# Two-layer trunk: top-256 sparse attention, gated convolutions and RMS norms

A Trainium2 kernel in Tile, and a series of changes to it. Each change is traced through the code, then its result is given.

The kernel runs 2048 tokens of width 1024 in four chunks of 512. A first phase normalises the input, projects keys, queries, index scores, convolution inputs and gates, finds top-256 thresholds, in `select` for chunks 1 to 3, runs chunk 0's attention, and spills the results to DRAM tiles. The second phase then runs `out_even`, `norm_odd`, `odd` and `out_odd` per chunk, while `weave` interleaves the next chunk's `attend` and `conv` generators between the projections. Large matmuls multiply fp16 high and low halves in `mm3`; a weight is staged as fp32, scaled, split by ScalarE and GpSimd or VectorE, and cached in `w_dr`. Semaphores and slot waits come from tracked tile accesses, and `paced` adds ordering edges that carry no semaphore.

## The inputs

The reference program's inputs, by name, type and shape:

~~~text
x: float32 [1, 2048, 1024]
positions: int32 [1, 2048]
norm_g: float32 [2, 1024]
w_in_even: float32 [1, 1024, 3272]
w_out_even: float32 [1, 1024, 1024]
conv_b_w: float32 [1, 31, 512]
conv_b_bias: float32 [1, 512]
conv_ln_g: float32 [1, 512]
conv_ln_b: float32 [1, 512]
w_in_odd: float32 [1, 1024, 4096]
conv_c_w: float32 [1, 3, 1024]
w_out_odd: float32 [1, 1024, 1024]
final_g: float32 [1024]
~~~

## The kernel

This version passes the check below. Parts that the changes do not touch are left out, as marked.

~~~python
import math
from contextlib import ExitStack
from statistics import NormalDist
import numpy as np
import concourse.bass as bass
import concourse.tile as tile
from concourse import mybir
from concourse.masks import make_identity
from concourse._compat import with_exitstack
FP32 = mybir.dt.float32
F16 = mybir.dt.float16
BF16 = mybir.dt.bfloat16
I32 = mybir.dt.int32
AF = mybir.ActivationFunctionType
ALU = mybir.AluOpType
PSUM = bass.MemoryType.PSUM
DRAM = bass.MemoryType.DRAM
P = 128
S = 2048
D = 1024
KD = D // P
NB = S // P
CH = 512
NCH = S // CH
TT = CH // P
H = 8
HD = 64
CW = 512
NJ = CW // P
CK = 31
TOPK = 256
EPS = 1e-6
NEG = -1e30
FAR = -3e38
TINY = 2.0 ** -119
TARGET = 248.5
SLACK = 57.0
NCOUNT = 7
NCAND = 16
NWT = 2
LOOK = 2
ALONE = 2
ATR = 3.5
CE, CX, CN0, CNR, R0, R1, R2 = 1.5, 3.0, 1.0, 0.85, 1.65, 1.65, 2.45
ORDER = ('ggqgqg', 'ggqgqg', 'gggg', 'qq')
EX = 1
TQ, TP = 2, 4
NA, NB1, KE, LG = 9, 7, 2, 1
SX = 2.0 ** 5
SW = 2.0 ** 8
SQ = 2.0 ** 4
SM = 2.0 ** 4
SY = 2.0 ** 2
UN = 1.0 / (SX * SW)
WT = 256
T_K, T_QI, T_KI, T_Q, T_GLU, T_GA, T_GB, NTE = 0, 1, 2, 3, 5, 9, 11, 13
NTW = D // WT
OFF = {}
# ... lines 59 to 62 left out
NPAR = _n
TAB_INV, TAB_Z, TAB_G, TAB_IDX, NTAB = 0, 64, 64 + NB, 64 + 2 * NB, 64 + 2 * NB + 18
@with_exitstack
def trunk_kernel(ctx: ExitStack, tc: tile.TileContext, xT, pos, wE, woE, wO, woO, par, tab, outT):
    nc = tc.nc
    V, A, G, T, SP = nc.vector, nc.scalar, nc.gpsimd, nc.tensor, nc.sync
    PL0, STK = G, V
    PRI = None
    XG = (1, 3, 5, 7)
    XLV, STV, RPV = 1, 1, 0
    const = ctx.enter_context(tc.tile_pool(name="const", bufs=1))
    dram = ctx.enter_context(tc.tile_pool(name="dram", bufs=1, space=DRAM))
    par_sb = const.tile([P, NPAR], FP32, name="par_sb")
    tab_sb = const.tile([P, NTAB], FP32, name="tab_sb")
    def pr(name):
        a, b = OFF[name]
        return par_sb[:, a:b]
    id32 = const.tile([P, P], FP32, name="id32")
    id16 = const.tile([P, P], F16, name="id16")
    ones = const.tile([P, P], FP32, name="ones")
    inv512 = const.tile([P, P], FP32, name="inv512")
    wi = const.tile([P, NB, H], FP32, name="wi")
    bad = const.tile([P, NB], FP32, name="bad")
    cwt = const.tile([P, NJ, CK], FP32, name="cwt")
    zpad = const.tile([P, CK - 1], FP32, name="zpad")
    k_dr = dram.tile([P, 2, S], F16, name="k_dr")
    v_dr = dram.tile([P, NB, 2, HD], F16, name="v_dr")
    q_dr = [dram.tile([P, H, P], F16, name=f"q_dr{b}") for b in range(NB)]
    ga_dr = [dram.tile([P, 4, P], FP32, name=f"ga_dr{b}") for b in range(NB)]
    sc_dr = {b: dram.tile([P, (b + 1) * P], FP32, name=f"sc_dr{b}") for b in range(TT, NB)}
    mb_dr = {b: dram.tile([P, (b + 1) * P], BF16, name=f"mb_dr{b}") for b in range(2, NB)}
    cg_dr = [dram.tile([P, CK - 1 + S], FP32, name=f"cg_dr{j}") for j in range(NJ)]
    ma_dr = dram.tile([P, 2, 4, CH], F16, name="ma_dr")
    gb_dr = [dram.tile([P, NJ, CH], FP32, name=f"gb_dr{c}") for c in range(NCH)]
    mc_dr = dram.tile([P, 2, NJ, CH], F16, name="mc_dr")
    xs_dr = [dram.tile([P, 2, KD, CH], F16, name=f"xs_dr{c}") for c in range(NCH)]
    wp = ctx.enter_context(tc.tile_pool(name="wp", bufs=NWT))
    stg = ctx.enter_context(tc.tile_pool(name="stg", bufs=2))
    xp = ctx.enter_context(tc.tile_pool(name="xp", bufs=2))
    w_dr = {}
    URGENT = {(wE.tensor.name, t) for t in (T_K, T_QI, T_KI)}
    state = {"mm": None, "gate": None, "first": None, "scanned": False}
    def paced(ins):
        if state["gate"] is not None:
            tc.add_manual_dep(ins.ins, state["gate"].ins.name, mybir.DependencyInfo(mybir.DependencyClass.NoSync, mybir.DependencyReason.DATA), reason="pace")
    def drain(gen):
        for _ in gen:
            pass
    def weave(main, steps=99, *fills):
        owed = [0.0] * len(fills)
        for n, _ in enumerate(main):
            state["gate"] = state["mm"]
            for i, (gen, rate) in enumerate(fills):
                owed[i] += rate
                while owed[i] >= 1.0:
                    owed[i] -= 1.0
                    next(gen, None)
            state["gate"] = None
            if n + 1 == steps:
                break
    def newton_rsqrt(pool, a, shape, tag, steps=3):
        r = pool.tile(shape, FP32, name=f"{tag}_r")[:, 0:a.shape[1]]
        t = pool.tile(shape, FP32, name=f"{tag}_t")[:, 0:a.shape[1]]
        ri = r.bitcast(I32)
        V.tensor_scalar(out=ri, in0=a.bitcast(I32), scalar1=1, scalar2=None, op0=ALU.logical_shift_right)
        V.tensor_scalar(out=ri, in0=ri, scalar1=-1.0, scalar2=float(0x5F3759DF), op0=ALU.mult, op1=ALU.add)
        for _ in range(steps):
            V.tensor_tensor(out=t, in0=r, in1=r, op=ALU.mult)
            V.scalar_tensor_tensor(out=t, in0=t, scalar=-0.5, in1=a, op0=ALU.mult, op1=ALU.mult)
            V.scalar_tensor_tensor(out=r, in0=t, scalar=1.5, in1=r, op0=ALU.add, op1=ALU.mult)
        return r
    def row_rstd(pool, ps_pool, sq, inv_n, out_scale, n=TT):
        return spread(ps_pool, row_diag(pool, ps_pool, sq, inv_n, out_scale, n), n)
    def row_diag(pool, ps_pool, sq, inv_n, out_scale, n=TT):
        st = ps_pool.tile([P, CH], FP32, name="ps_m")
        for i in range(n):
            T.matmul(out=st[:, i:i + 1], lhsT=sq[:, i * P:(i + 1) * P], rhs=ones[:, 0:1], start=True, stop=True)
        a = pool.tile([P, TT], FP32, name="rs_a")[:, 0:n]
        V.tensor_scalar(out=a, in0=st[:, 0:n], scalar1=inv_n, scalar2=EPS, op0=ALU.mult, op1=ALU.add)
        r = newton_rsqrt(pool, a, [P, TT], "rs")[:, 0:n]
        dg = pool.tile([P, TT, P], FP32, name="rs_d", bufs=1)
# ... lines 144 to 146 left out
    def spread(ps_pool, dg, n=TT):
        rb = ps_pool.tile([P, CH], FP32, name="ps_m")
        paced(T.matmul(out=rb[:, 0:n * P], lhsT=ones, rhs=dg[:, 0:n, :].rearrange("p i t -> p (i t)"), start=True, stop=True))
        return rb
    def square_into(pool, acc, t, first, eng, tile=None):
        if first:
            A.activation(out=acc, in_=t, func=AF.Square)
            return
        s = tile() if tile else pool.tile([P, CH], FP32, name="sq", bufs=1)
        s = s[:, 0:t.shape[1]]
        A.activation(out=s, in_=t, func=AF.Square)
        paced(eng.tensor_tensor(out=acc, in0=acc, in1=s, op=ALU.add))
    def split(out_hi, out_lo, src, eng=V):
        A.copy(out=out_hi, in_=src)
        return eng.tensor_tensor(out=out_lo, in0=src, in1=out_hi, op=ALU.subtract)
    def mm3(out, sh, sl, mh, ml):
        for k in range(KD):
            T.matmul(out=out, lhsT=sh(k), rhs=mh(k), start=k == 0, stop=False)
            T.matmul(out=out, lhsT=sh(k), rhs=ml(k), start=False, stop=False)
            state["mm"] = T.matmul(out=out, lhsT=sl(k), rhs=mh(k), start=False, stop=k == KD - 1)
        if state["first"] is None:
            state["first"] = state["mm"]
    def weight(pool, stage_pool, src, t):
        key = (src.tensor.name, t)
        wt = pool.tile([P, 2, KD, WT], F16, name="wt")
# ... lines 172 to 174 left out
        w_dr[key] = dram.tile([P, 2, KD, WT], F16, name=f"w_{key[0]}_{t}")
        for q in range(4):
            ks = slice(2 * q, 2 * q + 2)
            st = stage_pool.tile([P, 2, WT], FP32, name="w_stage")
            SP.dma_start(out=st, in_=src[t, :, ks, :])
            if key in URGENT:
                A.activation(out=wt[:, 0, ks, :], in_=st, func=AF.Copy, scale=SW)
                paced(V.scalar_tensor_tensor(out=wt[:, 1, ks, :], in0=st, scalar=SW, in1=wt[:, 0, ks, :], op0=ALU.mult, op1=ALU.subtract))
            else:
                A.activation(out=st, in_=st, func=AF.Copy, scale=SW)
                A.copy(out=wt[:, 0, ks, :], in_=st)
                G.tensor_tensor(out=wt[:, 1, ks, :], in0=st, in1=wt[:, 0, ks, :], op=ALU.subtract)
        SP.dma_start(out=w_dr[key], in_=wt)
        return wt
    GATES = ((T_GB, 0), (T_GB, 1), (T_GA, 0), (T_GA, 1))
    def gates(c, units, chan, new):
        for first, t in units:
            wt = weight(wp, stg, wE, first + t)
            for z in range(2):
                ps = chan(wt, z)
                g = new()
                A.activation(out=g, in_=ps, func=AF.Silu, scale=UN)
                if first == T_GB:
                    SP.dma_start(out=gb_dr[c][:, 2 * t + z, :], in_=g)
                else:
                    for i in range(TT):
                        SP.dma_start(out=ga_dr[c * TT + i][:, 2 * t + z, :], in_=g[:, i * P:(i + 1) * P])
            yield
    def conv_norm(c, pool, aux, ps_pool, sink, sums=None):
        cv = pool.tile([P, NJ, CH], FP32, name="cv")
        s = pool.tile([P, CH], FP32, name="cn_s")
        cb, lng, lnb = pr("cb"), pr("lg"), pr("lb")
        for j in range(NJ):
            ci = pool.tile([P, CK - 1 + CH], FP32, name="cin")
# ... lines 209 to 222 left out
        mu = ps_pool.tile([P, CH], FP32, name="ps_m")
        T.matmul(out=mu, lhsT=inv512, rhs=s, start=True, stop=True)
        ssq = pool.tile([P, CH], FP32, name="cn_q")
# ... lines 226 to 233 left out
        for j in range(NJ):
# ... lines 235 to 237 left out
            th = pool.tile([P, CH], FP32, name="cn_s")
            A.activation(out=th, in_=x, func=AF.Tanh, scale=0.5)
            V.scalar_tensor_tensor(out=x, in0=th, scalar=1.0, in1=x, op0=ALU.add, op1=ALU.mult)
            gb = pool.tile([P, CH], FP32, name="cn_q")
# ... lines 242 to 245 left out
    def general(scs, get):
        bl = sorted(scs)
        nb, wmax = len(bl), (bl[-1] + 1) * P
        def small(name, dt=FP32):
            return get(name, TT, dt)[:, 0:nb]
        cur, tr, acc = small("cur", I32), small("try", I32), small("acc", I32)
# ... lines 252 to 255 left out
        def count(th, out, op):
            for n, b in enumerate(bl):
                junk = get("junk", wmax, BF16)
                V.tensor_scalar(out=junk[:, 0:(b + 1) * P], in0=scs[b], scalar1=th[:, n:n + 1], scalar2=0.0, op0=op, op1=ALU.add, accum_out=out[:, n:n + 1])
        def keep(data):
            V.tensor_scalar(out=acc, in0=cnt, scalar1=float(TOPK), scalar2=None, op0=ALU.is_ge)
            V.copy_predicated(out=cur, mask=acc, data=data)
# ... lines 263 to 271 left out
        for n, b in enumerate(bl):
            W = (b + 1) * P
# ... lines 274 to 281 left out
    LSC = HD ** -0.5 / (SQ * SQ)
    SEG, SSEG = 1024, 512
    def attention(blocks, tiles, scores, context, vv, eng, look, sink):
        group = tiles["av"]
        def begin(b):
            W = (b + 1) * P
            qs = tiles["qs"]()
            SP.dma_start(out=qs, in_=q_dr[b])
            mb = tiles["mb"]()[:, 0:W]
            if b < 2:
                G.memset(mb, 0.0)
                G.affine_select(out=mb[:, b * P:W], in_=mb[:, b * P:W], pattern=[[-1, P]], compare_op=ALU.is_ge, fill=NEG, base=0, channel_multiplier=1)
            else:
                SP.dma_start(out=mb, in_=mb_dr[b])
            return {"b": b, "qs": qs, "mb": mb, "ss": tiles["ss"]()}
        def weights_of(blk, h):
            b, mb = blk["b"], blk["mb"]
            W = (b + 1) * P
# ... lines 300 to 319 left out
            return parts
        def values_of(blk, h, parts):
            b, i = blk["b"], h % group
            if i == 0:
                state["av"] = context()
            if h == 0:
                blk["an"] = tiles["a"]()
                blk["ga"] = tiles["ga"]()
                SP.dma_start(out=blk["ga"], in_=ga_dr[b])
            av, an = state["av"], blk["an"]
            for kt, hi, lo in parts:
                if b < TT:
                    T.matmul(out=av, lhsT=hi, rhs=vv[:, kt, 0, :], start=kt == 0, stop=False)
                    T.matmul(out=av, lhsT=hi, rhs=vv[:, kt, 1, :], start=False, stop=False)
                    T.matmul(out=av, lhsT=lo, rhs=vv[:, kt, 0, :], start=False, stop=kt == b)
                    continue
                order = ((hi, 2 * HD), (lo, HD)) if kt == 0 else ((lo, HD), (hi, 2 * HD))
                for n, (p, w) in enumerate(order):
                    ins = T.matmul(out=av[:, i, 0:w], lhsT=p, rhs=vv[:, kt].rearrange("p a d -> p (a d)")[:, 0:w], start=kt + n == 0, stop=kt == b and n == 1)
                    if kt + n == 0:
                        paced(ins)
            if b < TT:
                A.copy(out=an[:, h, :], in_=av)
            elif i == group - 1:
                part = an[:, h - i:h + 1, :]
                A.copy(out=part, in_=av[:, :, 0:HD])
                V.tensor_tensor(out=part, in0=av[:, :, HD:2 * HD], in1=part, op=ALU.add)
        def end(blk):
            b, an, ss = blk["b"], blk["an"], blk["ss"]
            ns = -(-(b + 1) * P // SSEG)
            rc = tiles["rc"]()
            if ns > 1:
                V.tensor_reduce(out=rc, in_=ss[:, :, 0:ns], axis=mybir.AxisListType.X, op=ALU.add)
                V.reciprocal(out=rc, in_=rc)
            else:
                V.reciprocal(out=rc, in_=ss[:, :, 0])
            V.tensor_scalar(out=rc, in0=rc, scalar1=SM / SQ, scalar2=None, op0=ALU.mult)
            V.tensor_tensor(out=an, in0=an, in1=rc.rearrange("p (h o) -> p h o", o=1).broadcast_to([P, H, HD]), op=ALU.mult)
            tp = tiles["tp"]()
            af = an.rearrange("p h d -> p (h d)")
            for n in range(4):
                T.transpose(out=tp[:, n, :], in_=af[:, n * P:(n + 1) * P], identity=id32)
            at2 = tiles["a2"]()
            V.tensor_tensor(out=at2, in0=tp, in1=blk["ga"], op=ALU.mult)
            sink(b, at2)
        waiting = []
        def retire():
            blk, h, parts = waiting.pop(0)
            values_of(blk, h, parts)
            if h == H - 1:
                end(blk)
        for b in blocks:
            blk = begin(b)
            for h in range(H):
                waiting.append((blk, h, weights_of(blk, h)))
                if len(waiting) > look:
                    retire()
# ... lines 377 to 380 left out
    with ExitStack() as es:
        csp = es.enter_context(tc.tile_pool(name="csp", bufs=1))
        e1 = es.enter_context(tc.tile_pool(name="e1", bufs=2))
        p0 = es.enter_context(tc.tile_pool(name="p0", bufs=2))
        cvp = es.enter_context(tc.tile_pool(name="cvp", bufs=1))
        at0 = es.enter_context(tc.tile_pool(name="at0", bufs=2))
        tk = es.enter_context(tc.tile_pool(name="tk", bufs=2))
        scp = es.enter_context(tc.tile_pool(name="scp", bufs=1))
        ps_p = es.enter_context(tc.tile_pool(name="ps_p", bufs=2, space=PSUM))
        ps_i = es.enter_context(tc.tile_pool(name="ps_i", bufs=2, space=PSUM))
        ps_t = es.enter_context(tc.tile_pool(name="ps_t", bufs=1, space=PSUM))
        ps_m = es.enter_context(tc.tile_pool(name="ps_m", bufs=1, space=PSUM))
        cos1 = csp.tile([P, NB, 32], FP32, name="cos1")
        sin1 = csp.tile([P, NB, 32], FP32, name="sin1")
        ki = csp.tile([P, 2, S], F16, name="ki")
        tiny = csp.tile([P, S], FP32, name="tiny")
        def load_x(c, k, t):
            SP.dma_start(out=t, in_=xT[k * P:(k + 1) * P, c * CH:(c + 1) * CH])
            return t
        def x_tile(c, k):
            t = p0.tile([P, CH], FP32, name="x_in", bufs=2)
            return load_x(c, k, t)
        def stats(c, held=None):
            eng = V if c <= STV else G
            acc = p0.tile([P, CH], FP32, name="ssum", bufs=1)
            for k in range(KD):
                x = held[k] if held else x_tile(c, k)
                square_into(p0, acc, x, k == 0, eng, (lambda: e1.tile([P, CH], FP32, name="th")) if c <= 1 else None)
            return acc
        def normalize(c, acc):
            g0 = pr("g0")
            rb = row_rstd(p0, ps_m, acc, 1.0 / D, SX)
            xh = xp.tile([P, KD, CH], F16, name="xh")
            xl = xp.tile([P, KD, CH], F16, name="xl")
# ... lines 415 to 421 left out
        def first_normalize(c, acc, held):
            g0 = pr("g0")
            rb = row_rstd(p0, ps_m, acc, 1.0 / D, SX)
            xh = xp.tile([P, KD, CH], F16, name="xh")
            xl = xp.tile([P, KD, CH], F16, name="xl")
            state["gate"] = state["rstd"]
            if c == 0:
                state["rstd0"] = state["rstd"]
            def then(ins):
                paced(ins)
                state["gate"] = ins
            def lo(k):
                if k in XG:
                    G.tensor_tensor(out=xl[:, k, :], in0=held[k], in1=xh[:, k, :], op=ALU.subtract)
                else:
                    then(V.tensor_tensor(out=xl[:, k, :], in0=held[k], in1=xh[:, k, :], op=ALU.subtract))
# ... lines 438 to 448 left out
        def reload(c):
            xh = xp.tile([P, KD, CH], F16, name="xh")
            xl = xp.tile([P, KD, CH], F16, name="xl")
            for k in range(0, KD, 4):
                SP.dma_start(out=xh[:, k:k + 4, :], in_=xs_dr[c][:, 0, k:k + 4])
                SP.dma_start(out=xl[:, k:k + 4, :], in_=xs_dr[c][:, 1, k:k + 4])
            return xh, xl
        def setup():
            make_identity(nc, id32)
            V.tensor_copy(out=id16, in_=id32)
            V.memset(ones, 1.0)
            V.memset(inv512, 1.0 / CW)
            V.memset(bad, 0.0)
# ... lines 462 to 468 left out
        def angles(posi):
            posf = p0.tile([P, NB], FP32, name="posf", bufs=1)
# ... lines 471 to 480 left out
            av = [e1.tile([P, 1024], FP32, name="relu").rearrange("p (n b f) -> p n b f", n=2, f=32) for _ in range(2)]
# ... lines 482 to 504 left out
        def first_natural(t, wt, xs, sink):
            ps = [ps_p.tile([P, 2, WT], FP32, name="ps_p")[:, 0, :] for _ in range(2)]
            wide = ps_i.tile([P, 2, 2, WT], FP32, name="ps_i")
# ... lines 508 to 514 left out
            for pair in range(2):
                u = e1.tile([P, 2, 4, HD], FP32, name="u")
# ... lines 517 to 520 left out
        def natural(t, c, xs, n, sink):
# ... lines 522 to 524 left out
            for pair in range(2):
                ps = ps_p.tile([P, 2, WT], FP32, name="ps_p")
# ... lines 527 to 530 left out
                u = e1.tile([P, 2, 4, HD], FP32, name="u")
# ... lines 532 to 534 left out
        def rope(u, b, nh):
            rot = e1.tile([P, 2, 4, HD], FP32, name="rot")
            tm = e1.tile([P, 2, 4, HD], FP32, name="rope_t", bufs=1)
# ... lines 538 to 549 left out
        def stacks(rot, h0, nh, stk, at):
            for z in range(2):
                A.copy(out=stk[:, z, at:at + nh, 0, :], in_=rot[:, z, h0:h0 + nh, :])
                STK.tensor_tensor(out=stk[:, z, at:at + nh, 1, :], in0=rot[:, z, h0:h0 + nh, :], in1=stk[:, z, at:at + nh, 0, :], op=ALU.subtract)
        def twice(rot, h, stk, at):
            for z in range(2):
                r = rot[:, z, h:h + 1, :].broadcast_to([P, 2, HD])
                A.copy(out=stk[:, z, at, :, :], in_=r)
                V.tensor_tensor(out=stk[:, z, at + 1, :, :], in0=r, in1=stk[:, z, at, :, :], op=ALU.subtract)
        def turn(stk):
            tp = ps_t.tile([P, 2, 4, P], F16, name="ps_t")
            sv = stk.rearrange("p z h a d -> p z h (a d)")
            for z in range(2):
                for h in range(4):
                    T.transpose(out=tp[:, z, h, :], in_=sv[:, z, h, :], identity=id16)
            return tp.rearrange("p z h t -> p h z t")
        def turn_into(out, stk, at, n):
            for z in range(2):
                SP.dma_start_transpose(out=out[:, :, z, :], in_=stk[:, z, at:at + n].rearrange("p h a d -> p (h a d)"))
        def new_stk():
            return e1.tile([P, 2, 4, 2, HD], F16, name="stk")
        def project(c, xs):
            qst = csp.tile([P, H, CH], F16, name="qst")
            def tok(pair):
                return slice(pair * 2 * P, (pair + 1) * 2 * P)
            def qdst(pair, h0, n):
                return qst[:, h0:h0 + n, tok(pair)].rearrange("p h (z t) -> p h z t", z=2)
            def sink_k(c, pair, u):
                b = c * TT + 2 * pair
                rot = rope(u, b, 4)
                vs = e1.tile([P, 2, 2, HD], F16, name="vs", bufs=1)
# ... lines 581 to 585 left out
                kst = e1.tile([P, 2, 2, P], F16, name="kst", bufs=1)
# ... lines 587 to 623 left out
        def queries(c, xs):
            for gi in range(2):
                def sink_q(c, pair, u):
# ... lines 627 to 630 left out
                    qs = e1.tile([P, 2, 4, P], F16, name="qs", bufs=1)
# ... lines 632 to 639 left out
        def index(c, qst, blocks):
            scs = {}
            first = cvp.tile([P, NJ, CH], FP32, name="cv") if c == 0 else None
            for i in blocks:
                b = c * TT + i
                W = (b + 1) * P
                if c == 0:
                    sc = first[:, i, 0:W]
                else:
                    sc = scp.tile([P, W], FP32, name=f"sc{i}", padded_shape=[P, (NB - TT + i + 1) * P])
                sm = tk.tile([P, 2], FP32, name=f"sm{i}")
                for sgi, s0 in enumerate(range(0, W, 1024)):
                    w = min(1024, W - s0)
                    for h in range(H):
                        ps = ps_i.tile([P, 1024], FP32, name="ps_i")
# ... lines 655 to 658 left out
                        rl = e1.tile([P, 1024], FP32, name="relu")
# ... lines 660 to 666 left out
        def best16(out, x):
            V.max(out=out[:, 0:8], in_=x)
            V.match_replace(out=x, in_to_replace=out[:, 0:8], in_values=x, imm_value=FAR)
            V.max(out=out[:, 8:16], in_=x)
        def select(c, scs):
            bl = sorted(scs)
            nb, b0 = len(bl), bl[0]
            def small(name, dt=FP32, bufs=2):
                return tk.tile([P, 2], dt, name=name, bufs=bufs)[:, 0:nb]
            mu, sg, sq = small("t_mu"), small("t_sg"), small("t_sq")
            for n, b in enumerate(bl):
                sc, sm, W = scs[b]
                junk = tk.tile([P, S], BF16, name="junk", bufs=1)
                A.activation(out=junk[:, 0:W], in_=sc, func=AF.Square, accum_out=sq[:, n:n + 1])
                if W > 1024:
                    V.tensor_scalar(out=mu[:, n:n + 1], in0=sm[:, 0:1], scalar1=sm[:, 1:2], scalar2=1.0 / W, op0=ALU.add, op1=ALU.mult)
                else:
                    V.tensor_scalar(out=mu[:, n:n + 1], in0=sm[:, 0:1], scalar1=1.0 / W, scalar2=None, op0=ALU.mult)
                V.tensor_scalar(out=sq[:, n:n + 1], in0=sq[:, n:n + 1], scalar1=1.0 / W, scalar2=None, op0=ALU.mult)
                G.affine_select(out=sc[:, b * P:W], in_=sc[:, b * P:W], pattern=[[-1, P]], compare_op=ALU.is_ge, fill=FAR, base=0, channel_multiplier=1)
                SP.dma_start(out=sc_dr[b], in_=sc)
            t = small("t_1")
            V.tensor_tensor(out=t, in0=mu, in1=mu, op=ALU.mult)
            V.tensor_tensor(out=sq, in0=sq, in1=t, op=ALU.subtract)
            V.tensor_scalar(out=sq, in0=sq, scalar1=1e-30, scalar2=None, op0=ALU.max)
            rs = newton_rsqrt(tk, sq, [P, nb], "vr", 2)
            V.tensor_tensor(out=sg, in0=sq, in1=rs, op=ALU.mult)
            wc = small("t_wc")
            for n, b in enumerate(bl):
                V.memset(wc[:, n:n + 1], 0.5 * scs[b][2] - TARGET)
            x = small("t_x", bufs=4)
            V.tensor_tensor(out=x, in0=sg, in1=tab_sb[:, TAB_Z + b0:TAB_Z + b0 + nb], op=ALU.mult)
            V.tensor_tensor(out=x, in0=x, in1=mu, op=ALU.add)
            g0, gmin = small("t_g0"), small("t_gmin")
            V.tensor_tensor(out=g0, in0=sg, in1=tab_sb[:, TAB_G + b0:TAB_G + b0 + nb], op=ALU.mult)
            V.tensor_scalar(out=gmin, in0=g0, scalar1=0.1, scalar2=None, op0=ALU.mult)
            xl, dl = None, None
            for it in range(NCOUNT):
                cn, d, t, xn = small("t_cn"), small("t_d", bufs=4), small("t_1"), small("t_x", bufs=4)
                for n, b in enumerate(bl):
                    sc, sm, W = scs[b]
                    junk = tk.tile([P, S], BF16, name="junk", bufs=1)
                    A.activation(out=junk[:, 0:W], in_=sc, func=AF.Sign, bias=x[:, n:n + 1], scale=-1.0, accum_out=cn[:, n:n + 1])
                g = g0
                if it > 0:
                    dx = small("t_dx")
                    V.tensor_tensor(out=dx, in0=xl, in1=x, op=ALU.subtract)
                V.scalar_tensor_tensor(out=d, in0=cn, scalar=-0.5, in1=wc, op0=ALU.mult, op1=ALU.add)
                V.tensor_tensor(out=t, in0=d, in1=d, op=ALU.mult)
                V.scalar_tensor_tensor(out=d, in0=t, scalar=SLACK, in1=d, op0=ALU.is_gt, op1=ALU.mult)
                if it > 0:
                    g = small("t_g")
                    V.scalar_tensor_tensor(out=g, in0=d, scalar=0.25, in1=dl, op0=ALU.add, op1=ALU.subtract)
                    V.reciprocal(out=g, in_=g)
# ... lines 721 to 725 left out
            cand = tk.tile([P, 2, NCAND + 1], FP32, name="t_cand")
            cn, Tt, Tn, j, j1 = small("t_cn"), small("t_T"), small("t_Tn"), small("t_j"), small("t_j1")
            pick = tk.tile([P, NCAND + 1], FP32, name="t_pick")
            slot = tab_sb[:, TAB_IDX:TAB_IDX + NCAND + 1]
            for n, b in enumerate(bl):
                sc, sm, W = scs[b]
                ge = tk.tile([P, S], BF16, name="mb")
                V.tensor_scalar(out=ge[:, 0:W], in0=sc, scalar1=x[:, n:n + 1], scalar2=0.0, op0=ALU.is_ge, op1=ALU.add, accum_out=cn[:, n:n + 1])
                parts = tk.tile([P, 2 * NCAND], FP32, name="t_parts")
                spans = [(s0, min(SEG, W - s0)) for s0 in range(0, W, SEG)]
                for k, (s0, w) in enumerate(spans):
                    mk = tk.tile([P, SEG], FP32, name="mk", bufs=1)[:, 0:w]
# ... lines 738 to 747 left out
            for n, b in enumerate(bl):
                sc, sm, W = scs[b]
                mb = tk.tile([P, S], BF16, name="mb")
# ... lines 751 to 755 left out
        def channels(c, xs):
            def chan(wt, half):
                ps = ps_p.tile([P, CH], FP32, name="ps_p")
                w = slice(half * P, (half + 1) * P)
                mm3(ps, lambda k: wt[:, 0, k, w], lambda k: wt[:, 1, k, w], lambda k: xs[0][:, k, :], lambda k: xs[1][:, k, :])
                return ps
            for j in range(NJ):
                wt = weight(wp, stg, wE, T_GLU + j)
                pg = chan(wt, 1)
                th = e1.tile([P, CH], FP32, name="th")
# ... lines 766 to 770 left out
            new = lambda: e1.tile([P, CH], FP32, name="th")
            yield from gates(c, GATES[0:KE if c + 1 == NCH else 4], chan, new)
        def first_attention():
            kk = at0.tile([P, 2, CH], F16, name="kk0", bufs=1)
            vv = at0.tile([P, TT, 2, HD], F16, name="vv0", bufs=1)
            SP.dma_start(out=kk, in_=k_dr[:, :, 0:CH])
            SP.dma_start(out=vv, in_=v_dr[:, 0:TT])
            def sink(b, a2):
                hl = p0.tile([P, 2, 4, P], F16, name="sq", bufs=1)
                split(hl[:, 0], hl[:, 1], a2)
                SP.dma_start(out=ma_dr[:, :, :, b * P:(b + 1) * P], in_=hl)
            def scores(h, qs, s0, w):
                ps = ps_i.tile([P, 1024], FP32, name="ps_i") if state["scanned"] else ps_m.tile([P, CH], FP32, name="ps_m")
# ... lines 784 to 788 left out
            def context():
                return ps_m.tile([P, CH], FP32, name="ps_m")[:, 0:HD]
            tiles = {
                "av": 1,
                "qs": lambda: at0.tile([P, H, P], F16, name="qs0", bufs=1),
                "mb": lambda: at0.tile([P, CH], BF16, name="mb0", bufs=1),
                "ga": lambda: p0.tile([P, 4, P], FP32, name="x_in", bufs=2),
                "lg": lambda: at0.tile([P, CH], FP32, name="lg0"),
                "pp": lambda: at0.tile([P, 2 * CH], F16, name="pp0"),
                "pt": lambda: at0.tile([P, 2 * TT, P], F16, name="pt0"),
                "a": lambda: at0.tile([P, H, HD], FP32, name="a0", bufs=1),
                "a2": lambda: p0.tile([P, 4, P], FP32, name="x_in", bufs=2),
                "m2": lambda: at0.tile([P, 1], FP32, name="m20"),
                "ss": lambda: at0.tile([P, H, 1], FP32, name="ss0"),
                "rc": lambda: at0.tile([P, H], FP32, name="rc0"),
                "tp": lambda: ps_m.tile([P, 4, P], FP32, name="ps_m"),
            }
            yield from attention(range(TT), tiles, scores, context, vv, PL0, 1, sink)
        def select_all(c, scs):
# ... lines 808 to 810 left out
            def get(name, w, dt):
                nm = {"eq": "mk", "junk": "mk", "mb": "mb"}.get(name, "s_" + name)
                return tk.tile([P, 2 * w if name == "eq" else w], dt, name=nm, bufs=2 if nm == "mb" else 1)
            general({b: scs[b][0] for b in scs}, get)
        posi = p0.tile([P, NB], I32, name="posi", bufs=1)
        raw = scp.tile([P, KD, WT], FP32, name="sc3", padded_shape=[P, KD, WT])
        def score_slot(i, n):
            return scp.tile([P, n, CH], FP32, name=f"sc{i}", padded_shape=[P, n, -(-(NB - TT + i + 1) * P // n)])
# ... lines 819 to 827 left out
        first_wt = wp.tile([P, 2, KD, WT], F16, name="wt")
# ... lines 829 to 833 left out
        w_dr[key] = dram.tile([P, 2, KD, WT], F16, name=f"w_{key[0]}_{key[1]}")
# ... lines 835 to 844 left out
        def scan(c, xs):
            qst = project(c, xs)
            select(c, index(c, qst, (0, 1)))
            select(c, index(c, qst, (2, 3)))
# ... lines 849 to 865 left out
        def conv_out(j, x):
            hl = p0.tile([P, 2, CH], F16, name="ssum", bufs=1)
            split(hl[:, 0, :], hl[:, 1, :], x)
            SP.dma_start(out=mc_dr[:, :, j, :], in_=hl)
# ... lines 870 to 881 left out
    mx = ctx.enter_context(tc.tile_pool(name="mx", bufs=1, reuse_waits="tile"))
    cvp2 = ctx.enter_context(tc.tile_pool(name="cvp2", bufs=1, reuse_waits="tile"))
    l1 = ctx.enter_context(tc.tile_pool(name="l1", bufs=2, reuse_waits="tile"))
    ps_w = ctx.enter_context(tc.tile_pool(name="ps_w", bufs=2, space=PSUM, reuse_waits="tile"))
    ps_n = ctx.enter_context(tc.tile_pool(name="ps_n", bufs=1, space=PSUM, reuse_waits="tile"))
    ps_c = ctx.enter_context(tc.tile_pool(name="ps_c", bufs=1, space=PSUM, reuse_waits="tile"))
    halo = const.tile([P, KD, 2], FP32, name="halo")
    G.memset(halo, 0.0)
    g1, gf, c3 = pr("g1"), pr("gf"), pr("c3")
    def mix(c):
        if c not in m:
            m[c] = mx.tile([P, KD, CH], F16, name="mh"), mx.tile([P, KD, CH], F16, name="ml")
        return m[c]
    def attend(c):
        def sink(b, a2):
            i = slice(b % TT * P, (b % TT + 1) * P)
            mh, ml = mix(c)
            split(mh[:, 0:4, i], ml[:, 0:4, i], a2)
        yield from attention(range(c * TT, (c + 1) * TT), tiles, scores, lambda: ps_v.tile([P, 4, 2 * HD], FP32, name="ps_v"), vv, G, LOOK, sink)
    def conv(c):
        def sink(j, x):
            mh, ml = mix(c)
            split(mh[:, 4 + j, :], ml[:, 4 + j, :], x)
        return conv_norm(c, cvp2, l1, ps_n, sink, lambda: ps_c.tile([P, CH], FP32, name="ps_c"))
    def out_even(c, mh, ml, x1, acc):
        for t in range(NTW):
            wt = weight(wp, stg, woE, t)
            for z in range(2):
                jt = 2 * t + z
                w = slice(z * P, (z + 1) * P)
                xi = l1.tile([P, CH], FP32, name="xi")
                SP.dma_start(out=xi, in_=xT[jt * P:(jt + 1) * P, c * CH:(c + 1) * CH])
                ps = ps_w.tile([P, CH], FP32, name="ps_w")
# ... lines 915 to 917 left out
            yield
    def norm_odd(x1, acc, work, *fills):
        with tc.high_priority(PRI):
            dg = row_diag(l1, ps_n, acc, 1.0 / D, SX)
# ... lines 922 to 928 left out
    def halves():
        return xp.tile([P, KD, CH], F16, name="xh"), xp.tile([P, KD, CH], F16, name="xl")
    def norm_all(x1, rb):
        nh, nl = halves()
        for k in range(KD):
            xn = l1.tile([P, CH], FP32, name="xi")
            V.scalar_tensor_tensor(out=xn, in0=x1[:, k, :], scalar=g1[:, k:k + 1], in1=rb, op0=ALU.mult, op1=ALU.mult)
            split(nh[:, k, :], nl[:, k, :], xn)
        return nh, nl
    def odd(nh, nl, yh, yl):
        def proj(wt, z):
            ps = ps_w.tile([P, CH], FP32, name="ps_w")
            w = slice(z * P, (z + 1) * P)
            mm3(ps, lambda k: wt[:, 0, k, w], lambda k: wt[:, 1, k, w], lambda k: nh[:, k, :], lambda k: nl[:, k, :])
            return ps
        for jt in range(KD):
            wt = weight(wp, stg, wO, 2 * jt)
            pc = proj(wt, 0)
            cs = l1.tile([P, CH], FP32, name="cs", bufs=1)
            A.activation(out=cs, in_=pc, func=AF.Copy, scale=UN)
            px = proj(wt, 1)
            cx = l1.tile([P, 2 + CH], FP32, name="cx", bufs=1)
            A.copy(out=cx[:, 0:2], in_=halo[:, jt, :])
            V.scalar_tensor_tensor(out=cx[:, 2:2 + CH], in0=px, scalar=UN, in1=cs, op0=ALU.mult, op1=ALU.mult)
            y = l1.tile([P, CH], FP32, name="y")
            A.activation(out=y, in_=cx[:, 0:CH], func=AF.Copy, scale=c3[:, 3 * jt:3 * jt + 1])
            A.copy(out=halo[:, jt, :], in_=cx[:, CH:CH + 2])
            for t in (1, 2):
                V.scalar_tensor_tensor(out=y, in0=cx[:, t:t + CH], scalar=c3[:, 3 * jt + t:3 * jt + t + 1], in1=y, op0=ALU.mult, op1=ALU.add)
            yield
            wt = weight(wp, stg, wO, 2 * jt + 1)
            pb = proj(wt, 0)
            V.scalar_tensor_tensor(out=y, in0=pb, scalar=0.5 * UN * UN * SY, in1=y, op0=ALU.mult, op1=ALU.mult)
            pg = proj(wt, 1)
            th = l1.tile([P, CH], FP32, name="th1")
            A.activation(out=th, in_=pg, func=AF.Tanh, scale=0.5 * UN)
            V.scalar_tensor_tensor(out=th, in0=th, scalar=1.0, in1=pg, op0=ALU.add, op1=ALU.mult)
            V.tensor_tensor(out=y, in0=y, in1=th, op=ALU.mult)
            split(yh[:, jt, :], yl[:, jt, :], y)
            yield
    def out_odd(c, x1, yh, yl, parts=1):
        acc = l1.tile([P, CH], FP32, name="ssum", bufs=1)
        w = CH // parts
        for n in range(parts):
            tok = slice(n * w, (n + 1) * w)
            for t in range(NTW):
                wt = weight(wp, stg, woO, t if n % 2 == 0 else NTW - 1 - t)
                for z in range(2):
                    jt = 2 * (t if n % 2 == 0 else NTW - 1 - t) + z
                    zs = slice(z * P, (z + 1) * P)
                    ps = ps_w.tile([P, CH], FP32, name="ps_w")[:, 0:w]
                    mm3(ps, lambda k: wt[:, 0, k, zs], lambda k: wt[:, 1, k, zs], lambda k: yh[:, k, tok], lambda k: yl[:, k, tok])
                    x = x1[:, jt, tok]
                    V.scalar_tensor_tensor(out=x, in0=ps, scalar=1.0 / (SY * SW), in1=x, op0=ALU.mult, op1=ALU.add)
                    square_into(l1, acc[:, tok], x, t + z == 0, V)
                yield
            rb = row_rstd(l1, ps_n, acc[:, tok], 1.0 / D, 1.0, w // P)
            for k in range(0, KD, parts):
                o = l1.tile([P, CH], FP32, name="y" if parts > 1 and k // parts % 2 else "xi").rearrange("p (z t) -> p z t", z=parts)
                for z in range(parts):
                    V.scalar_tensor_tensor(out=o[:, z, :], in0=x1[:, k + z, tok], scalar=gf[:, k + z:k + z + 1], in1=rb[:, 0:w], op0=ALU.mult, op1=ALU.mult)
                rows = outT[k * P:(k + parts) * P, c * CH + n * w:c * CH + (n + 1) * w]
                SP.dma_start(out=rows.rearrange("(z p) t -> p z t", z=parts), in_=o)
    m = {}
    def rows():
        return l1.tile([P, KD, CH], FP32, name="x1"), l1.tile([P, CH], FP32, name="ssum", bufs=1)
    def last_gates():
        xh, xl = held_last
        def chan(wt, z):
            ps = ps_w.tile([P, CH], FP32, name="ps_w")
            w = slice(z * P, (z + 1) * P)
            mm3(ps, lambda k: wt[:, 0, k, w], lambda k: wt[:, 1, k, w], lambda k: xh[:, k, :], lambda k: xl[:, k, :])
            return ps
        yield from gates(NCH - 1, GATES[KE:], chan, lambda: l1.tile([P, CH], FP32, name="th1"))
    late = last_gates()
    x1, acc = rows()
    weave(late, LG)
    for z in range(2):
# ... lines 1007 to 1009 left out
    cnv = conv(1)
    even = out_even(0, *m[0], x1, acc)
    weave(even, EX, (cnv, CX))
    drain(even)
    n = norm_odd(x1, acc, late)
    drain(late)
    yh, yl = halves()
    main = odd(*n, yh, yl)
    weave(main, ALONE, (cnv, CN0))
    fl = const.tile([P, 1], FP32, name="fl")
    V.tensor_reduce(out=fl, in_=bad, axis=mybir.AxisListType.X, op=ALU.max)
    fps = ps_n.tile([P, CH], FP32, name="ps_m")
    state["gate"] = state["mm"]
    paced(T.matmul(out=fps[:, 0:1], lhsT=ones, rhs=fl, start=True, stop=True))
    state["gate"] = None
    fi = const.tile([P, 1], I32, name="fi")
    V.tensor_scalar(out=fi, in0=fps[:, 0:1], scalar1=0.5, scalar2=None, op0=ALU.is_gt)
    rv = nc.values_load(fi[0:1, 0:1], min_val=0, max_val=1)
    with tc.If(rv > 0):
        with tc.tile_pool(name="fb", bufs=1) as fb:
            for c in range(1, NCH):
                scs = {}
                for i in range(TT):
                    b = c * TT + i
                    scs[b] = fb.tile([P, S], FP32, name=f"f_sc{i}")[:, 0:(b + 1) * P]
                    SP.dma_start(out=scs[b], in_=sc_dr[b])
                general(scs, lambda n, w, dt: fb.tile([P, 2 * w if n == "eq" else w], dt, name=f"f_{n}"))
    kvp = ctx.enter_context(tc.tile_pool(name="kvp", bufs=1, reuse_waits="tile"))
    at = ctx.enter_context(tc.tile_pool(name="at", bufs=2, reuse_waits="tile"))
    ps_q = ctx.enter_context(tc.tile_pool(name="ps_q", bufs=3, space=PSUM, reuse_waits="tile"))
    ps_v = ctx.enter_context(tc.tile_pool(name="ps_v", bufs=1, space=PSUM, reuse_waits="tile"))
    kk = kvp.tile([P, 2, S], F16, name="kk")
    vv = kvp.tile([P, NB, 2, HD], F16, name="vv")
    SP.dma_start(out=kk, in_=k_dr)
    SP.dma_start(out=vv, in_=v_dr)
    def scores(h, qs, s0, w):
        ps = ps_q.tile([P, SSEG], FP32, name="ps_q")
        for a in range(2):
            ins = T.matmul(out=ps[:, 0:w], lhsT=qs[:, h, :], rhs=kk[:, a, s0:s0 + w], start=a == 0, stop=a == 1)
            if s0 + a == 0:
                paced(ins)
        return ps
    tiles = {
        "av": 4,
        "qs": lambda: at.tile([P, H, P], F16, name="qs_a"),
        "mb": lambda: at.tile([P, S], BF16, name="mb_a", bufs=1),
        "ga": lambda: at.tile([P, 4, P], FP32, name="ga_a", bufs=1),
        "lg": lambda: at.tile([P, SSEG], FP32, name="lg", bufs=8),
        "pp": lambda: at.tile([P, 2 * SSEG], F16, name="pp", bufs=4),
        "pt": lambda: at.tile([P, 2 * SSEG // P, P], F16, name="pt", bufs=8),
        "a": lambda: at.tile([P, H, HD], FP32, name="a_nat"),
        "a2": lambda: at.tile([P, 4, P], FP32, name="a_nat"),
        "m2": lambda: at.tile([P, S // SSEG], FP32, name="m2"),
        "ss": lambda: at.tile([P, H, S // SSEG], FP32, name="ss_a"),
        "rc": lambda: at.tile([P, H], FP32, name="rc_a"),
        "tp": lambda: ps_n.tile([P, 4, P], FP32, name="ps_m"),
    }
    for c in range(NCH):
        att = attend(c + 1) if c + 1 < NCH else iter(())
        if c > 0:
            cnv = conv(c + 1) if c + 1 < NCH else iter(())
            x1, acc = rows()
            weave(out_even(c, *m[c], x1, acc), 99, (cnv, CNR), (att, R0))
            n = norm_odd(x1, acc, late, (cnv, CNR), (att, R1))
            weave(late, 99, (cnv, CNR), (att, R1))
            yh, yl = halves()
            main = odd(*n, yh, yl)
        weave(main, 99, (cnv, CNR if c else CN0), (att, R1 if c else R2))
        late = out_odd(c, x1, yh, yl, 2 if c + 1 == NCH else 1)
        drain(att)
        drain(cnv)
    drain(late)
def _tables():
# ... lines 1083 to 1086 left out
    nd = NormalDist()
    for b in range(2, NB):
        for p in range(P):
            n = b * P + p + 1
            z = nd.inv_cdf(1.0 - TARGET / n)
            t[p, TAB_Z + b] = z
            t[p, TAB_G + b] = 1.0 / (n * nd.pdf(z))
    t[:, TAB_IDX:TAB_IDX + NCAND + 1] = np.arange(NCAND + 1)
    return t
def kernel(x, positions, norm_g, w_in_even, w_out_even, conv_b_w, conv_b_bias, conv_ln_g, conv_ln_b,
# ... lines 1097 to 1099 left out
    def cols(v, n):
        return np.asarray(v).reshape(n, P).T
    def tiled(w, tiles):
        w = np.asarray(w)
        out = np.zeros((len(tiles), P, KD, WT), w.dtype)
# ... lines 1105 to 1137 left out
    args = [nc.dram_tensor(n, a.shape, mybir.dt.from_np(a.dtype), kind="ExternalInput").ap() for n, a in arrays.items()]
    args.append(nc.dram_tensor("out_0_dram", (D, S), FP32, kind="ExternalOutput").ap())
# ... lines 1140 to 1144 left out
~~~

## The check

Each version is built for the chip and then run in the instruction-level simulator with its race detector on. The run must end, and the outputs must be finite and agree with the reference within bounds. A version can fail by a data race (a PSUM bank conflict among them), a semaphore race, a deadlock, NaN or inf, wrong values, a read of memory that it has not written, or a refusal by the build. The simulator fills memory that was never written with NaN and refuses most reads of bytes that still belong to an earlier tile. Tile gives a tile its slot at its first write; tiles of one tag take their slots in the order in which the code first writes them, while other ready work may be reordered; a deadlock over slots is found when the kernel is built.

## Change 1, to the kernel above

This one passes the check and is taken as given; some later changes start from it.

~~~diff
--- before.py
+++ after.py
@@ -101,7 +101,7 @@
     xp = ctx.enter_context(tc.tile_pool(name="xp", bufs=2))
     w_dr = {}
     URGENT = {(wE.tensor.name, t) for t in (T_K, T_QI, T_KI)}
-    state = {"mm": None, "gate": None, "first": None, "scanned": False}
+    state = {"mm": None, "gate": None, "first": None, "stage": None, "scanned": False}
     def paced(ins):
         if state["gate"] is not None:
             tc.add_manual_dep(ins.ins, state["gate"].ins.name, mybir.DependencyInfo(mybir.DependencyClass.NoSync, mybir.DependencyReason.DATA), reason="pace")
~~~

## Change 2, on top of change 1

~~~diff
--- before.py
+++ after.py
@@ -39,9 +39,9 @@
 NCAND = 16
 NWT = 2
 LOOK = 2
-ALONE = 2
+ALONE = 1
 ATR = 3.5
-CE, CX, CN0, CNR, R0, R1, R2 = 1.5, 3.0, 1.0, 0.85, 1.65, 1.65, 2.45
+CE, CX, CN0, CNR, R0, R1, R2 = 1.5, 3.0, 1.0, 0.85, 1.65, 1.65, 2.3
 ORDER = ('ggqgqg', 'ggqgqg', 'gggg', 'qq')
 EX = 1
 TQ, TP = 2, 4
@@ -175,7 +175,7 @@
         w_dr[key] = dram.tile([P, 2, KD, WT], F16, name=f"w_{key[0]}_{t}")
         for q in range(4):
             ks = slice(2 * q, 2 * q + 2)
-            st = stage_pool.tile([P, 2, WT], FP32, name="w_stage")
+            st = state["stage"]() if state["stage"] else stage_pool.tile([P, 2, WT], FP32, name="w_stage")
             SP.dma_start(out=st, in_=src[t, :, ks, :])
             if key in URGENT:
                 A.activation(out=wt[:, 0, ks, :], in_=st, func=AF.Copy, scale=SW)
@@ -691,9 +691,14 @@
             V.tensor_scalar(out=sq, in0=sq, scalar1=1e-30, scalar2=None, op0=ALU.max)
             rs = newton_rsqrt(tk, sq, [P, nb], "vr", 2)
             V.tensor_tensor(out=sg, in0=sq, in1=rs, op=ALU.mult)
+            onV = (1,) if b0 == NB - 2 else ()
             wc = small("t_wc")
+            if onV:
+                mul = small("t_mul", bufs=1)
+                V.memset(mul, -0.5)
+                V.memset(mul[:, 1:2], 1.0)
             for n, b in enumerate(bl):
-                V.memset(wc[:, n:n + 1], 0.5 * scs[b][2] - TARGET)
+                V.memset(wc[:, n:n + 1], 0.5 * scs[b][2] - TARGET if n not in onV else -TARGET)
             x = small("t_x", bufs=4)
             V.tensor_tensor(out=x, in0=sg, in1=tab_sb[:, TAB_Z + b0:TAB_Z + b0 + nb], op=ALU.mult)
             V.tensor_tensor(out=x, in0=x, in1=mu, op=ALU.add)
@@ -705,13 +710,20 @@
                 cn, d, t, xn = small("t_cn"), small("t_d", bufs=4), small("t_1"), small("t_x", bufs=4)
                 for n, b in enumerate(bl):
                     sc, sm, W = scs[b]
+                    if n in onV:
+                        V.tensor_scalar(out=tk.tile([P, S], BF16, name="mb")[:, 0:W], in0=sc, scalar1=x[:, n:n + 1], scalar2=0.0, op0=ALU.is_ge, op1=ALU.add, accum_out=cn[:, n:n + 1])
+                        continue
                     junk = tk.tile([P, S], BF16, name="junk", bufs=1)
                     A.activation(out=junk[:, 0:W], in_=sc, func=AF.Sign, bias=x[:, n:n + 1], scale=-1.0, accum_out=cn[:, n:n + 1])
                 g = g0
                 if it > 0:
                     dx = small("t_dx")
                     V.tensor_tensor(out=dx, in0=xl, in1=x, op=ALU.subtract)
-                V.scalar_tensor_tensor(out=d, in0=cn, scalar=-0.5, in1=wc, op0=ALU.mult, op1=ALU.add)
+                if onV:
+                    V.tensor_tensor(out=d, in0=cn, in1=mul, op=ALU.mult)
+                    V.tensor_tensor(out=d, in0=d, in1=wc, op=ALU.add)
+                else:
+                    V.scalar_tensor_tensor(out=d, in0=cn, scalar=-0.5, in1=wc, op0=ALU.mult, op1=ALU.add)
                 V.tensor_tensor(out=t, in0=d, in1=d, op=ALU.mult)
                 V.scalar_tensor_tensor(out=d, in0=t, scalar=SLACK, in1=d, op0=ALU.is_gt, op1=ALU.mult)
                 if it > 0:
@@ -990,8 +1002,17 @@
                 rows = outT[k * P:(k + parts) * P, c * CH + n * w:c * CH + (n + 1) * w]
                 SP.dma_start(out=rows.rearrange("(z p) t -> p z t", z=parts), in_=o)
     m = {}
+    spare = []
     def rows():
-        return l1.tile([P, KD, CH], FP32, name="x1"), l1.tile([P, CH], FP32, name="ssum", bufs=1)
+        x1 = spare.pop() if spare else l1.tile([P, KD, CH], FP32, name="x1")
+        return x1, l1.tile([P, CH], FP32, name="ssum", bufs=1)
+    def stage_in(x):
+        slots = x.rearrange("p (n a) t -> p n (a t)", n=KD)
+        turn = [0]
+        def slot():
+            turn[0] += 1
+            return slots[:, turn[0] % KD, :].rearrange("p (k w) -> p k w", k=2)
+        return slot
     def last_gates():
         xh, xl = held_last
         def chan(wt, z):
@@ -1002,6 +1023,8 @@
         yield from gates(NCH - 1, GATES[KE:], chan, lambda: l1.tile([P, CH], FP32, name="th1"))
     late = last_gates()
     x1, acc = rows()
+    spare.append(l1.tile([P, KD, CH], FP32, name="x1"))
+    state["stage"] = stage_in(spare[0])
     weave(late, LG)
     for z in range(2):
         SP.dma_start(out=mix(0)[z][:, 4:8, :], in_=mc_dr[:, z])
~~~

The change stages weights through a spare `x1` tile, counts one block of `select` on the vector engine, and lowers `ALONE` and `R2`. Two things are to be checked: whether no `weight` call stages through `state["stage"]` once `rows` has handed `spare[0]` out as `x1`, and whether `cn`, `mul` and `wc` give the `onV` block the same `d` as the sign count.

`stage_in(spare[0])` cuts the [128, 8, 512] tile into eight slots, one per row `x1[:, k, :]`, and the diff's one assignment to `state["stage"]` leaves it set. `late = out_odd(0, ...)` is a generator: it is created in pass `c` = 0, and its body starts in pass 1. There `x1, acc = rows()` has already popped the spare, and `out_even(1, *m[1], x1, acc)` has been woven to its end.

`out_odd` requests the four `woO` tiles for the first time, so each is staged: 4 weights × 4 quarters = 16 stagings over 8 slots. Every row of chunk 1's `x1` is overwritten twice with weights times 256. All accesses are to one tile and are kept in program order, so no race arises. `out_odd(1, ...)` then adds its projection to those weights through `in1=x`, and tokens 512 to 1023 come out wrong.

The count itself agrees. For block 15, `mul` is 1.0 and `wc` is -248.5, so `d` is the count minus 248.5, which the sign form also gives apart from half counts at ties.

Verdict: it gives wrong values.

Result: the version gave wrong values.

~~~text
output 0 (1, 2048, 1024): relative error 7.073e-01 (under 2e-2 is asked for); farthest at (0, 930, 956): -13.146456718444824 for 6.710147857666016
~~~

## Change 3, on top of change 1

~~~diff
--- before.py
+++ after.py
@@ -39,9 +39,9 @@
 NCAND = 16
 NWT = 2
 LOOK = 2
-ALONE = 2
+ALONE = 1
 ATR = 3.5
-CE, CX, CN0, CNR, R0, R1, R2 = 1.5, 3.0, 1.0, 0.85, 1.65, 1.65, 2.45
+CE, CX, CN0, CNR, R0, R1, R2 = 1.5, 3.0, 1.0, 0.85, 1.65, 1.65, 2.3
 ORDER = ('ggqgqg', 'ggqgqg', 'gggg', 'qq')
 EX = 1
 TQ, TP = 2, 4
@@ -175,7 +175,7 @@
         w_dr[key] = dram.tile([P, 2, KD, WT], F16, name=f"w_{key[0]}_{t}")
         for q in range(4):
             ks = slice(2 * q, 2 * q + 2)
-            st = stage_pool.tile([P, 2, WT], FP32, name="w_stage")
+            st = state["stage"]() if state["stage"] else stage_pool.tile([P, 2, WT], FP32, name="w_stage")
             SP.dma_start(out=st, in_=src[t, :, ks, :])
             if key in URGENT:
                 A.activation(out=wt[:, 0, ks, :], in_=st, func=AF.Copy, scale=SW)
@@ -355,19 +355,26 @@
                 V.reciprocal(out=rc, in_=ss[:, :, 0])
             V.tensor_scalar(out=rc, in0=rc, scalar1=SM / SQ, scalar2=None, op0=ALU.mult)
             V.tensor_tensor(out=an, in0=an, in1=rc.rearrange("p (h o) -> p h o", o=1).broadcast_to([P, H, HD]), op=ALU.mult)
-            tp = tiles["tp"]()
-            af = an.rearrange("p h d -> p (h d)")
+            blk["af"] = an.rearrange("p h d -> p (h d)")
+        def hand_over(blk):
+            b, af, tp = blk["b"], blk["af"], tiles["tp"]()
             for n in range(4):
-                T.transpose(out=tp[:, n, :], in_=af[:, n * P:(n + 1) * P], identity=id32)
+                ins = T.transpose(out=tp[:, n, :], in_=af[:, n * P:(n + 1) * P], identity=id32)
+                if n == 0:
+                    paced(ins)
             at2 = tiles["a2"]()
             V.tensor_tensor(out=at2, in0=tp, in1=blk["ga"], op=ALU.mult)
             sink(b, at2)
         waiting = []
+        ended = []
         def retire():
             blk, h, parts = waiting.pop(0)
+            if ended:
+                hand_over(ended.pop())
             values_of(blk, h, parts)
             if h == H - 1:
                 end(blk)
+                ended.append(blk)
         for b in blocks:
             blk = begin(b)
             for h in range(H):
@@ -378,6 +385,7 @@
         while waiting:
             retire()
             yield
+        hand_over(ended.pop())
     with ExitStack() as es:
         csp = es.enter_context(tc.tile_pool(name="csp", bufs=1))
         e1 = es.enter_context(tc.tile_pool(name="e1", bufs=2))
@@ -691,9 +699,14 @@
             V.tensor_scalar(out=sq, in0=sq, scalar1=1e-30, scalar2=None, op0=ALU.max)
             rs = newton_rsqrt(tk, sq, [P, nb], "vr", 2)
             V.tensor_tensor(out=sg, in0=sq, in1=rs, op=ALU.mult)
+            onV = (1,) if b0 == NB - 2 else ()
             wc = small("t_wc")
+            if onV:
+                mul = small("t_mul", bufs=1)
+                V.memset(mul, -0.5)
+                V.memset(mul[:, 1:2], 1.0)
             for n, b in enumerate(bl):
-                V.memset(wc[:, n:n + 1], 0.5 * scs[b][2] - TARGET)
+                V.memset(wc[:, n:n + 1], 0.5 * scs[b][2] - TARGET if n not in onV else -TARGET)
             x = small("t_x", bufs=4)
             V.tensor_tensor(out=x, in0=sg, in1=tab_sb[:, TAB_Z + b0:TAB_Z + b0 + nb], op=ALU.mult)
             V.tensor_tensor(out=x, in0=x, in1=mu, op=ALU.add)
@@ -705,13 +718,20 @@
                 cn, d, t, xn = small("t_cn"), small("t_d", bufs=4), small("t_1"), small("t_x", bufs=4)
                 for n, b in enumerate(bl):
                     sc, sm, W = scs[b]
+                    if n in onV:
+                        V.tensor_scalar(out=tk.tile([P, S], BF16, name="mb")[:, 0:W], in0=sc, scalar1=x[:, n:n + 1], scalar2=0.0, op0=ALU.is_ge, op1=ALU.add, accum_out=cn[:, n:n + 1])
+                        continue
                     junk = tk.tile([P, S], BF16, name="junk", bufs=1)
                     A.activation(out=junk[:, 0:W], in_=sc, func=AF.Sign, bias=x[:, n:n + 1], scale=-1.0, accum_out=cn[:, n:n + 1])
                 g = g0
                 if it > 0:
                     dx = small("t_dx")
                     V.tensor_tensor(out=dx, in0=xl, in1=x, op=ALU.subtract)
-                V.scalar_tensor_tensor(out=d, in0=cn, scalar=-0.5, in1=wc, op0=ALU.mult, op1=ALU.add)
+                if onV:
+                    V.tensor_tensor(out=d, in0=cn, in1=mul, op=ALU.mult)
+                    V.tensor_tensor(out=d, in0=d, in1=wc, op=ALU.add)
+                else:
+                    V.scalar_tensor_tensor(out=d, in0=cn, scalar=-0.5, in1=wc, op0=ALU.mult, op1=ALU.add)
                 V.tensor_tensor(out=t, in0=d, in1=d, op=ALU.mult)
                 V.scalar_tensor_tensor(out=d, in0=t, scalar=SLACK, in1=d, op0=ALU.is_gt, op1=ALU.mult)
                 if it > 0:
@@ -990,8 +1010,17 @@
                 rows = outT[k * P:(k + parts) * P, c * CH + n * w:c * CH + (n + 1) * w]
                 SP.dma_start(out=rows.rearrange("(z p) t -> p z t", z=parts), in_=o)
     m = {}
+    spare = []
     def rows():
-        return l1.tile([P, KD, CH], FP32, name="x1"), l1.tile([P, CH], FP32, name="ssum", bufs=1)
+        x1 = spare.pop() if spare else l1.tile([P, KD, CH], FP32, name="x1")
+        return x1, l1.tile([P, CH], FP32, name="ssum", bufs=1)
+    def stage_in(x):
+        slots = x.rearrange("p (n a) t -> p n (a t)", n=KD)
+        turn = [0]
+        def slot():
+            turn[0] += 1
+            return slots[:, turn[0] % KD, :].rearrange("p (k w) -> p k w", k=2)
+        return slot
     def last_gates():
         xh, xl = held_last
         def chan(wt, z):
@@ -1002,6 +1031,8 @@
         yield from gates(NCH - 1, GATES[KE:], chan, lambda: l1.tile([P, CH], FP32, name="th1"))
     late = last_gates()
     x1, acc = rows()
+    spare.append(l1.tile([P, KD, CH], FP32, name="x1"))
+    state["stage"] = stage_in(spare[0])
     weave(late, LG)
     for z in range(2):
         SP.dma_start(out=mix(0)[z][:, 4:8, :], in_=mc_dr[:, z])
@@ -1075,6 +1106,7 @@
             yh, yl = halves()
             main = odd(*n, yh, yl)
         weave(main, 99, (cnv, CNR if c else CN0), (att, R1 if c else R2))
+        state["stage"] = None
         late = out_odd(c, x1, yh, yl, 2 if c + 1 == NCH else 1)
         drain(att)
         drain(cnv)
~~~

The change stages weights through a spare `x1` until `state["stage"]` is cleared, counts one `select` block on the vector engine, and defers each block's transposes to `hand_over`. Two things are to be checked: whether all staging in `spare[0]` precedes its use as `x1`, and whether each `hand_over` finishes with `af` and `blk["ga"]` before the next block's `values_of` needs their slots.

Chunk 0's `rows()` runs before `spare.append(...)`, so the two `x1` slots go to chunk 0 and to the spare. `odd` yields 16 times, fewer than 99, so `weave(main, 99, ...)` exhausts it in pass 0 and `state["stage"] = None` follows. `out_odd(0)` starts only in pass 1 and stages in `stg`; `spare.pop()` is in pass 1 too. All staging therefore precedes the tile's use as `x1`, and tracking on that one tile makes the later writes wait.

A block enters `ended` at `h` = 7. The next `retire` handles head 0 of the following block and calls `hand_over` before `values_of`. In `first_attention`, with `a0` at one slot, the transposes read `af` ahead of the next `A.copy` into `an`. `tp` is read out before the next `context()` wants the single `ps_m` slot. `x_in` has two slots: `ga` holds one, `a2` takes the other, and both are done with before the next `ga`. In `attend` the one `ga_a` slot and the two `a_nat` slots turn over in the same order, and `tp` is read out inside `hand_over`. Under `weave`, the gate that `paced` uses in `hand_over` is an earlier `mm3` matmul. The last block is handed over after the `while` loop.

Verdict: it passes the check.

Result: the version passed the check.

## Change 4, on top of change 3

~~~diff
--- before.py
+++ after.py
@@ -369,9 +369,9 @@
         ended = []
         def retire():
             blk, h, parts = waiting.pop(0)
-            if ended:
+            values_of(blk, h, parts)
+            if h == 1 and ended:
                 hand_over(ended.pop())
-            values_of(blk, h, parts)
             if h == H - 1:
                 end(blk)
                 ended.append(blk)
~~~

The change moves `hand_over` in `retire` to after `values_of` and runs it only when `h == 1`. Two things are to be checked: whether the "a", "ga", "a2", `context` and "tp" tiles, first written in the new order, can all get slots within their `bufs`, and whether every block, the last included, is handed over exactly once with its own `af` and `ga`.

In `first_attention`, `a0` has one slot, and `context()` and `tp` share the single `ps_m` slot. Block 0's `a0` stays held until the transposes of `hand_over` have read `af`. Under the new order, `values_of` for block 1, heads 0 and 1, comes first.

At head 0 the context matmuls take `ps_m`. `A.copy(out=an[:, h, :], in_=av)`, which would free it, is the first write of block 1's `a0` and waits for block 0's slot. That slot waits for the transposes; they write `tp`, a later `ps_m` tile, which waits for the context tile. The circle is closed with one slot on each side. Score tiles drawn from `ps_m` queue behind the same holder.

A second circle lies in `x_in`, with two slots: `ga` of blocks 0 and 1 fill both, and block 0's `ga` is released only by the instruction that first writes `a2`. The transposes feed that instruction, so `ps_m` stops the build first. The bookkeeping is right: each block is popped once at `h` = 1, and the last after the loop, with its own `af` and `ga`.

Verdict: it deadlocks.

Result: the version deadlocked.

~~~text
DeadlockException: Deadlock detected!
Tile w_stage_14921 (needed by I-14922, InstDMACopy from kernel.py::179) is waiting for a slot of tag 'w_stage' (without tag= or offset=, a tile's tag is its name) of pool 'stg' (bufs=2); all of that tag's slots are held by w_stage_14911, w_stage_14916.
Tile qs0_6007 (needed by I-6008, InstDMACopy from kernel.py::289) is waiting for a slot of tag 'qs0' (without tag= or offset=, a tile's tag is its name) of pool 'at0' (bufs=1); all of that tag's slots are held by qs0_5578.
Tile mb0_6009 (needed by I-6010, InstDMACopy from kernel.py::295) is waiting for a slot of tag 'mb0' (without tag= or offset=, a tile's tag is its name) of pool 'at0' (bufs=1); all of that tag's slots are held by mb0_5580.
[cut]
~~~
